# A change to a kernel

A Trainium2 kernel in raw Bass for eight cores. Each change is traced through the code before it is run; then its result is given, and at the end why.

## The inputs

From the reference program:

~~~python
D_MODEL = 1024
BATCH = 1
SEQ = 1024
DEPTH = 1
DEC_BATCH = 8
DEC_SEQ = 8
PAST_LEN = 8192
PAGE_SIZE = 128
D_MIX = D_MODEL
D_RG = D_MIX // 2
D_SG = D_MIX - D_RG
RG_HEADS = 8
RG_HEAD_DIM = D_RG // RG_HEADS
SG_HEADS = 8
SG_HEAD_DIM = D_SG // SG_HEADS
CHUNK = 128
CONV_W = 4
LRU_C = 8.0
D_FF = 4 * D_MODEL
D_IN = 2 * D_RG + 2 * D_SG
EPS = 1e-6
kernel_name = 'hymba_rglru_gmlp_decoder_step'
_drawn_inputs = setup_inputs
def setup_inputs(seed: int = 0) -> dict:
    key = jax.random.key(seed)
    ks = jax.random.split(key, 32)
    f32 = jnp.float32
    def nrm(k, shape, scale):
        return jax.random.normal(k, shape, f32) * scale
    p_lru = jax.random.uniform(ks[12], (DEPTH, D_RG), f32, 0.9, 0.999)
    return {
        'x_prompt': nrm(ks[0], (BATCH, SEQ, D_MODEL), 1.0),
        'x_sample': nrm(ks[1], (DEC_BATCH, DEC_SEQ, D_MODEL), 1.0),
        'c_prompt': nrm(ks[2], (BATCH, D_MODEL), 1.0),
        'c_sample': nrm(ks[3], (DEC_BATCH, D_MODEL), 1.0),
        'state_conv': nrm(ks[4], (DEPTH, DEC_BATCH, CONV_W - 1, D_RG), 1.0),
        'state_rglru': nrm(ks[5], (DEPTH, DEC_BATCH, D_RG), 0.5),
        'w_ada': nrm(ks[6], (DEPTH, D_MODEL, 6 * D_MODEL), 0.5 * D_MODEL ** -0.5),
        'b_ada': nrm(ks[7], (DEPTH, 6 * D_MODEL), 0.1),
        'g_mix': 1.0 + nrm(ks[8], (DEPTH, D_MODEL), 0.1),
        'g_ffn': 1.0 + nrm(ks[9], (DEPTH, D_MODEL), 0.1),
        'w_in': nrm(ks[10], (DEPTH, D_MODEL, D_IN), D_MODEL ** -0.5),
        'conv_w': nrm(ks[11], (DEPTH, CONV_W, D_RG), CONV_W ** -0.5),
        'conv_b': nrm(ks[13], (DEPTH, D_RG), 0.02),
        'w_ra': nrm(ks[14], (DEPTH, RG_HEADS, RG_HEAD_DIM, RG_HEAD_DIM), RG_HEAD_DIM ** -0.5),
        'b_ra': nrm(ks[15], (DEPTH, RG_HEADS, RG_HEAD_DIM), 0.02),
        'w_ri': nrm(ks[16], (DEPTH, RG_HEADS, RG_HEAD_DIM, RG_HEAD_DIM), RG_HEAD_DIM ** -0.5),
        'b_ri': nrm(ks[17], (DEPTH, RG_HEADS, RG_HEAD_DIM), 0.02),
        'lru_l': jnp.log(p_lru) - jnp.log1p(-p_lru),
        'ln_v_g': 1.0 + nrm(ks[18], (DEPTH, D_SG), 0.1),
        'ln_v_b': nrm(ks[19], (DEPTH, D_SG), 0.02),
        'w_s': nrm(ks[20], (DEPTH, SG_HEADS, CHUNK, CHUNK), 0.5 * CHUNK ** -0.5),
        'b_s': 1.0 + nrm(ks[21], (DEPTH, SG_HEADS, CHUNK), 0.1),
        'g_rg': 1.0 + nrm(ks[22], (DEPTH, D_RG), 0.1),
        'g_sg': 1.0 + nrm(ks[23], (DEPTH, D_SG), 0.1),
        'w_out': nrm(ks[24], (DEPTH, D_MIX, D_MODEL), D_MIX ** -0.5),
        'w_ff1': nrm(ks[25], (DEPTH, D_MODEL, D_FF), D_MODEL ** -0.5),
        'w_ff2': nrm(ks[26], (DEPTH, D_FF, D_MODEL), D_FF ** -0.5),
        'g_final': 1.0 + nrm(ks[27], (D_MODEL,), 0.1),
    }
def setup_inputs(seed=0):
    import zlib
    import numpy as np
    out = dict(_drawn_inputs(seed))
    spreads = {}
    factors = {'b_ra': 8.0, 'b_ri': 8.0, 'ln_v_g': 7.918, 'ln_v_b': 8.0}
    for name, (base, spread) in spreads.items():
        noise = np.random.default_rng([zlib.crc32(name.encode()), seed]).standard_normal(out[name].shape)
        drawn = base * np.exp(spread * noise) if base else spread * noise
        out[name] = __import__('jax').numpy.asarray(drawn.astype(out[name].dtype))
    for name, factor in factors.items():
        out[name] = (out[name] * factor).astype(out[name].dtype)
    return out
~~~

## The kernel

This version passes the check below. Parts that the changes do not touch are left out, as marked.

~~~python
from contextlib import ExitStack
import numpy as np
import concourse.bass as bass
import concourse.mybir as mybir
from concourse.bass_utils import run_bass_kernel_spmd
F32 = mybir.dt.float32
ALU = mybir.AluOpType
ACT = mybir.ActivationFunctionType
CORES = 8
P = 128
D = 1024
KD = D // P
SEQ = 1024
CHUNK = SEQ // CORES
TB = 8
OWN = CHUNK + TB
TOK = SEQ + TB
OWN0 = TOK - OWN
D_RG = D_SG = D // 2
JB = D_RG // P
D_FF = 4 * D
CONV_W = 4
HALO = CONV_W - 1
HEADS, HD = 8, 64
# ... lines 25 to 27 left out
SMP0 = SMP_HALO + HALO
ROW_W = SMP0 + TB + 2
# ... lines 30 to 33 left out
assert sum(n for _, n in SCAN_GROUPS) == SCAN_W and ROW_W >= SCAN_W + HALO
GROUPS = [(0, 344), (344, 344), (688, 346)]
SS_GROUPS = [(SEQ, TB), (0, 512), (512, 512)]
EXT = OWN + 2
LAST_PROMPT = SEQ - GROUPS[2][0]
N_ADA = 6 * KD
C_BADA, C_GMIX, C_GFFN, C_GFIN = 0, N_ADA, N_ADA + KD, N_ADA + 2 * KD
# ... lines 41 to 49 left out
ADA, TILES, STRIPS = 12, 4, 4
# ... lines 51 to 71 left out
ROW_STEPS, ROWS_X = 2, 3
V_NORMED = 8
def plan_banks():
# ... lines 75 to 78 left out
    def groups(name, banks):
        for g, bank in enumerate(banks):
            take((name, g), bank)
    def take_all(*takes):
        for name, bank in takes:
            take(name, bank)
# ... lines 85 to 93 stand in the diff
    groups("gr1", (4, 5, 6))
    groups("gi1", (7, 3, 4))
    take("adaR4", 5)
    groups("xr3", (0, 1, 2))
    take_all(("v0", 6), ("v1", 7), ("adaR5", 3))
    groups("gr2", (4, 5, 0))
    groups("gi2", (1, 2, 4))
    take_all(("u0", 6), ("u1", 7), ("vt", 5), ("vts", 0), ("adaR6", 3))
    groups("gr3", (1, 2, 4))
    groups("gi3", (5, 0, 1))
    take_all(("mixs", 2), ("mix", 3), ("adaR7", 4), ("adaR8", 0), ("ss_sg", 2), ("adaR9", 1))
    groups("out", (5, 6, 7))
    take_all(("ss_rg", 2), ("adaR10", 0), ("adaR11", 1), ("ss_x1", 2))
    groups("y", (0, 1, 2))
    take("ss_y", 7)
    return use
USE = plan_banks()
# ... lines 111 to 121 stand in the diff
    ln_d = dram("ln", [P, 2, D_SG])
    y_d = dram("y", [P, KD, OWN], "ExternalOutput")
    v_d = dram("v", [P, JB, OWN], "ExternalOutput")
    tails_d = dram("tails", [P, JB, 8], "ExternalOutput")
    with ExitStack() as ctx:
        sem = lambda name: ctx.enter_context(nc.semaphore(name))
        psum = [ctx.enter_context(nc.psum_tensor(f"bank{b}", [P, 512], F32)) for b in range(8)]
# ... lines 129 to 136 left out
        def new(name, shape, dt=F32):
            return at(name, shape, space(int(np.prod(shape))), dt)
# ... lines 139 to 141 left out
        w_xr = at("w_xr_sb", [2, KD, D_RG // 2], off_xr)
        off_hm = space(KD * (TOK + 2))
        hm = at("hm", [KD, TOK + 2], off_hm)
        over_w_xr, over_hm = at("over_w_xr", [PIECE], off_xr), at("over_hm", [2, PIECE], off_hm)
        slots = [ring[:, n, :] for n in range(RING)] + [over_w_xr[:, :], over_hm[:, 0, :], over_hm[:, 1, :]]
        rstd_x = new("rstd_x", [TOK])
        off_t = [space(ROWS_X * ROW_W)] + [space(2 * ROW_W) for _ in range(4)]
        row = at("row", [ROWS_X, ROW_W], off_t[0])
        xc, rr, ig, aa = (at(n, [2, ROW_W], o) for n, o in zip(("xc", "rr", "ig", "aa"), off_t[1:]))
        squares_x = [t[:, b, 0:TOK] for t in (rr, aa) for b in range(2)] + [ig[:, 1, 0:TOK]]
        ss_x = ig[:, 0, 0:TOK]
        sq_x = lambda k: squares_x[(k - 1) % 5] if k > 0 else ss_x
# ... lines 154 to 160 left out
        x1 = new("x1", [KD, OWN])
        RG = new("RG", [JB, OWN])
        vT = new("vT", [JB, OWN])
        SG = new("SG", [JB, OWN])
        off_v_tok = space(2 * D_SG)
        v_tok = at("v_tok", [2, D_SG], off_v_tok)
        sq_sg = at("sq_sg", [JB, OWN], off_v_tok)
        sq_rg = new("sq_rg", [JB, OWN])
# ... lines 169 to 174 stand in the diff
        gates = new("gates_sb", [2, JB, P])
        wsT = new("wsT", [HEADS, CHUNK])
        bs = new("bs_sb", [JB, OWN])
        ln = new("ln_sb", [2, D_SG])
        ones = new("ones", [P])
        ada_t = new("ada_t", [2, P])
        ident = new("ident", [P])
        eps = new("eps", [1])
        tails = new("tails_sb", [JB, 8])
        rs = new("rs", [5, OWN])
        shift = new("shift", [4 * JB, 2])
        bn, mv, v_std = new("bn", [2, 6]), new("mv", [2, 2]), new("v_std", [2])
        lam = new("lam", [7, JB])
        decay, decay_n = new("decay", [JB]), new("decay_n", [JB])
        full = [sem(f"bank{b}_full") for b in range(8)]
# ... lines 190 to 199 stand in the diff
            y_full x2_done y_ready""".split()
        S = {n: sem(n) for n in names}
        slot_of = lambda name: SLOT[AT[name]]
# ... lines 203 to 208 stand in the diff
            kind, i = name
            if kind == "ada":
                when_full(eng, f"adaR{i}")
            elif kind == "out":
                when_full(eng, ("out", 1 + i))
            elif kind == "ff":
                eng.wait_ge(S["ff2_done"], i + 1)
            else:
                when_full(eng, f"{kind}1")
        def claim(pe, name):
            bank, turn = USE[name]
            if turn > 0:
                pe.wait_ge(free[bank], turn)
            return psum[bank]
        def when_full(eng, name):
            bank, turn = USE[name]
            eng.wait_ge(full[bank], turn + 1)
            return psum[bank]
        def when_read(eng, name):
            bank, turn = USE[name]
            eng.wait_ge(free[bank], turn + 1)
        full_of = lambda name: full[USE[name][0]]
        free_of = lambda name: free[USE[name][0]]
# ... lines 232 to 237 left out
        T_XR, T_YG, T_V, T_U = (JB * i for i in range(4))
        block = ctx.enter_context(nc.Block())
        @block.sync
        def _(sp):
            def load(i):
                before = [n for n in range(i) if SLOT[n] == SLOT[i]]
                if before:
                    piece_read(sp, ORDER[before[-1]])
                elif SLOT[i] == RING:
                    when_full(sp, ("xr3", 2))
                elif SLOT[i] > RING:
                    when_full(sp, "u1")
                to = slots[SLOT[i]]
                if ORDER[i][0] != "ff":
                    sp.dma_start(to, pieces_d[i]).then_inc(slot_in[SLOT[i]], 16)
                else:
                    half = PIECE // 2
# ... lines 255 to 274 stand in the diff
            sp.dma_start(wsT[:], ws_d).then_inc(S["ws_in"], 16)
            sp.dma_start(ln[:], ln_d).then_inc(S["ln_in"], 16)
            sp.dma_start(bs[:], bs_d).then_inc(S["bs_in"], 16)
            for i in range(7, len(ORDER)):
                load(i)
            for h in range(2):
                sp.wait_ge(S["y_ready"], h + 1)
                sp.dma_start(y_d[:, 4 * h:4 * h + 4, :], y_out[:, 4 * h:4 * h + 4, :]).then_inc(S["y_stored"], 16)
            sp.wait_ge(S["y_stored"], 32)
            sp.wait_ge(S["v_stored"], 16)
            sp.wait_ge(S["tails_stored"], 16)
        @block.gpsimd
        def _(pool):
# ... lines 288 to 290 left out
            g.memset(ident[:], 0.0).then_inc(S["consts_set"], 1)
# ... lines 292 to 295 left out
            def halo(j):
                if j >= ROWS_X:
                    pool.wait_ge(S["term_done"], j - ROWS_X + 1)
                g.memset(row[:, j % ROWS_X, 0:HALO], 0.0).then_inc(S["halo_done"], 1)
                g.memset(row[:, j % ROWS_X, SMP0 + TB:ROW_W], 0.0).then_inc(S["halo_done"], 1)
                g.tensor_copy(row[:, j % ROWS_X, SMP_HALO:SMP0], par[:, C_STATE + HALO * j:C_STATE + HALO * j + HALO]
                              ).then_inc(S["halo_done"], 1)
            def keep_rows(j):
                pool.wait_ge(S["row_step"], ROW_STEPS * (j + 1))
                g.tensor_copy(tails[:, j, 0:HALO], row[:, j % ROWS_X, SMP_HALO - HALO:SMP_HALO])
                g.tensor_copy(tails[:, j, HALO:2 * HALO], row[:, j % ROWS_X, SMP0 + TB - HALO:SMP0 + TB]).then_inc(S["row_kept"], 1)
            def gate_input(j):
                b = j % 2
                when_read(pool, (f"gi{j}", 2))
                g.tensor_tensor(ig[:, b, 0:SCAN_W], ig[:, b, 0:SCAN_W], xc[:, b, 0:SCAN_W], ALU.mult
                                ).then_inc(S["ix_done"], 1)
            def keep_state(j):
                b = j % 2
                pool.wait_ge(S["scan_done"], j + 1)
                g.tensor_copy(tails[:, j, 6:7], rr[:, b, SEQ - 1:SEQ])
                g.tensor_copy(tails[:, j, 7:8], rr[:, b, SCAN_SMP + TB - 1:SCAN_SMP + TB]).then_inc(S["h_tail"], 1)
            g.tensor_copy(hm[:, :, SEQ:TOK], par[:, C_XS:C_XS + KD * TB].rearrange("p (k t) -> p k t", k=KD)
# ... lines 318 to 326 stand in the diff
            keep_rows(2)
            gate_input(0)
            gate_input(1)
# ... lines 330 to 342 left out
            for i in range(3):
                o0, o1 = 3 * i, min(3 * i + 3, KD)
                pool.wait_ge(S["x1_done"], o1)
                g.tensor_tensor(sq_own[:, o0:o1, :], x1[:, o0:o1, :], x1[:, o0:o1, :], ALU.mult).then_inc(S["x_out_sq"], 1)
        @block.tensor
# ... lines 348 to 356 stand in the diff
                    for e in range(STRIPS):
                        last = mm(bank[32 * e:32 * e + 32, 0:P], silu[:, k, :], w[:, k, e, :],
# ... lines 359 to 377 stand in the diff
                bank = claim(pe, ("ss_x", i))
                mm(bank[:, 0:n], ones[:], ss_x[:, c:c + n], start=True, stop=True).then_inc(full_of(("ss_x", i)), 1)
            def gate_products(j, q):
                if j == 0 and q == 0:
                    pe.wait_ge(S["gates_in"], 16)
                pe.wait_ge(S["tap_done"], HALO * (j + 1))
                name = ("gr", "gi")[q]
                for i, (c, n) in enumerate(SCAN_GROUPS):
                    bank = claim(pe, (f"{name}{j}", i))
                    mm(bank[:, 0:n], gates[:, q, j, :], xc[:, j % 2, c:c + n], start=True, stop=True
                       ).then_inc(full_of((f"{name}{j}", i)), 1)
# ... lines 389 to 394 stand in the diff
                    o = 2 * h + q
                    for k in range(KD):
                        last = mm(bank[:, EXT * q:EXT * q + EXT], w[:, k, P * o:P * o + P], hm[:, k, OWN0:TOK + 2],
                                  start=k == 0, stop=k == KD - 1)
                last.then_inc(full_of(f"{name}{h}"), 1)
            def v_by_token(use, c, n):
                pe.wait_ge(S["v_done"], 2 * JB)
                bank = claim(pe, use)
                for j in range(JB):
                    last = nc.tensor.transpose(bank[0:n, P * j:P * j + P], vT[:, j, c:c + n], ident[:])
                last.then_inc(full_of(use), 1)
            def mix_tokens(use, i, n):
# ... lines 407 to 409 left out
                for h in range(HEADS):
                    e, j = h % 2, h // 2
                    last = mm(bank[HD * e:HD * e + HD, n * j:n * j + n], v_tok[0:n, i, HD * h:HD * h + HD],
                              wsT[0:n, h, 0:n], start=True, stop=True)
                last.then_inc(full_of(use), 1)
            def sum_own(use, squares, tiles, ready):
                bank = claim(pe, use)
                for k in range(tiles):
                    if k in ready:
                        pe.wait_ge(*ready[k])
                    last = mm(bank[:, 0:OWN], ones[:], squares[:, k, :], start=k == 0, stop=k == tiles - 1)
# ... lines 421 to 440 stand in the diff
                gate_products(j, 0)
                gate_products(j, 1)
            ada_rows(4)
# ... lines 444 to 446 left out
            ada_rows(5)
# ... lines 448 to 462 left out
            def project_out(k0, ready, o0=0, o1=KD):
                pe.wait_ge(ready, JB)
                for o in range(o0, o1):
# ... lines 466 to 471 left out
                    for k in range(k0, k0 + JB):
                        last = mm(bank[:, OWN * (o % 3):OWN * (o % 3) + OWN], w[:, k, P * (o % 4):P * (o % 4) + P],
                                  merged[:, k, :], start=k == JB and o % 3 == 0, stop=k == JB - 1, skip_group_check=True)
                    if k0 == 0 and (o % 3 == 2 or o == KD - 1):
                        last.then_inc(full_of(("out", o // 3)), 1)
# ... lines 477 to 482 left out
            def ff_in(b):
# ... lines 484 to 494 left out
                for c, k in order:
# ... lines 496 to 498 left out
                    last = mm(psum[3 + b % 2][:, EXT * c:EXT * c + EXT], w[:, k, P * c:P * c + P], hf[:, k, :],
                              start=k == 0 and (b > 0 or c == 0), stop=k == KD - 1, skip_group_check=b == 0)
                last.then_inc(S["ff1_done"], 1)
            def ff_out(b):
# ... lines 503 to 507 left out
                for o in range(KD):
# ... lines 509 to 511 left out
                    for c in range(2):
                        last = mm(psum[i][:, OWN * q:OWN * q + OWN], w[:, c, P * o:P * o + P],
                                  hidden[:, b % 2, c, :], start=b == 0 and c == 0 and q == 0,
                                  stop=final and c == 1, skip_group_check=True)
                    if final:
                        last.then_inc(S["y_full"], 1)
                if not final:
                    last.then_inc(S["ff2_done"], 1)
# ... lines 520 to 527 left out
        def _(act):
            s = nc.scalar
            act.dma_start(par[:], par_d).then_inc(S["par_in"], 16)
            act.wait_ge(S["cond_in"], 16)
# ... lines 532 to 559 stand in the diff
            def gate_values(j):
                b = j % 2
                if j >= 2:
                    act.wait_ge(S["rg_done"], j - 1)
                    act.wait_ge(S["h_tail"], j - 1)
                for name, dst, bias in (("gr", rr, C_BRA), ("gi", ig, C_BRI)):
                    for i, (c, n) in enumerate(SCAN_GROUPS):
                        bank = when_full(act, (f"{name}{j}", i))
                        s.activation(dst[:, b, c:c + n], bank[:, 0:n], ACT.Sigmoid, bias=par_at(bias + j)
                                     ).then_inc(free_of((f"{name}{j}", i)), 1)
            def decays(j):
# ... lines 571 to 573 left out
                act.wait_ge(S["lam_step"], LAM_STEPS)
# ... lines 575 to 579 left out
                act.wait_ge(S["row_kept"], j + 1)
                act.wait_ge(S["tap_done"], HALO * (j + 1))
                s.activation(row[:, j % ROWS_X, 0:SCAN_W], aa[:, b, 0:SCAN_W], ACT.Square).then_inc(S["act_chain"], 1)
            def roots(j):
                act.wait_ge(S["a_kept"], 3 * j + 3)
                s.activation(row[:, j % ROWS_X, 0:SCAN_W], row[:, j % ROWS_X, 0:SCAN_W], ACT.Sqrt).then_inc(S["root_done"], 1)
# ... lines 586 to 593 left out
            def square_rg(j):
                act.wait_ge(S["rg_done"], j + 1)
                s.activation(sq_rg[:, j, :], RG[:, j, :], ACT.Square).then_inc(S["rg_sq"], 1)
# ... lines 597 to 609 left out
            for i, (r, use) in enumerate(((P, "vt"), (TB, "vts"))):
                bank = when_full(act, use)
                s.activation(v_tok[0:r, i, :], bank[0:r, 0:D_SG], ACT.Copy).then_inc(free_of(use), 1)
# ... lines 613 to 618 left out
            def root(use, n, d):
                bank = when_full(act, use)
                s.activation(rs[:, n, :], bank[:, 0:OWN], ACT.Sqrt, bias=eps[:], scale=1.0 / d).then_inc(free_of(use), 1)
            act.wait_ge(S["sg_done"], 2 * JB)
            s.activation(sq_sg[:], SG[:], ACT.Square).then_inc(S["sg_sq"], 1)
# ... lines 624 to 627 left out
            root("ss_rg", N_RG, D_RG)
            def squares(i):
                act.wait_ge(S["x2_done"], min(3 * i + 3, KD))
                s.activation(sq_own[:, 3 * i:min(3 * i + 3, KD), :], x1[:, 3 * i:min(3 * i + 3, KD), :], ACT.Square
# ... lines 632 to 638 stand in the diff
            for i in range(3):
                squares(i)
            root("ss_y", N_Y, D)
        @block.vector
        def _(dve):
            v = nc.vector
            v.memset(silu[:, :, 2:32], 0.0).then_inc(S["silu_ready"], 1)
            dve.wait_ge(S["silu_step"], 1)
            v.tensor_tensor(silu[:, :, 0:2], silu[:, :, 0:2], cond[:], ALU.mult).then_inc(S["silu_ready"], 1)
            dve.wait_ge(S["par_in"], 16)
            def add_square(k):
                dve.wait_ge(S["x_sq"], k + 1)
                if k > 1:
                    dve.wait_ge(S["x_sq_added"], k - 1)
                v.tensor_tensor(ss_x, ss_x, sq_x(k), ALU.add).then_inc(S["x_sq_added"], 1)
            def add_bias(i):
                bank = when_full(dve, f"adaR{i}")
                turned = ada_t[:, i % 2, :]
                v.transpose(turned, bank[:, 0:P]).then_inc(free_of(f"adaR{i}"), 1)
                when_read(dve, f"adaR{i}")
                v.tensor_tensor(ada[:, 4 * i:4 * i + TILES, :],
                                turned.rearrange("p (m r) -> p m r", m=TILES)[:, :, 0:2],
                                par[:, C_BADA + 4 * i:C_BADA + 4 * i + TILES].unsqueeze(2).to_broadcast([P, TILES, 2]),
                                ALU.add).then_inc(S["ada_ready"], 1)
                dve.wait_ge(S["ada_ready"], i + 1)
            def gain(dst, m, c, k0, k1):
                v.scalar_tensor_tensor(dst[:, k0:k1, :], ada[:, m:m + k1 - k0, :], 1.0,
                                       par[:, c + k0:c + k1].unsqueeze(2).to_broadcast([P, k1 - k0, 2]), ALU.add, ALU.mult
# ... lines 667 to 682 stand in the diff
            v.scalar_tensor_tensor(lam[:, 0, :], raw_l, -1.0, raw_l, ALU.mult, ALU.max).then_inc(S["lam_step"], 1)
            steps = [1]
            def step(ins):
                steps[0] += 1
                ins.then_inc(S["lam_step"], 1)
                dve.wait_ge(S["lam_step"], steps[0])
            u, num, s1, s2, ser, low = (lam[:, i, :] for i in (1, 2, 3, 4, 5, 6))
            dve.wait_ge(S["lam_exp"], 1)
# ... lines 691 to 693 left out
            step(v.tensor_tensor(s2, s1, s1, ALU.mult))
            step(v.tensor_scalar(ser, s2, 1.0 / 17.0, None, ALU.mult))
            for d in (15, 13, 11, 9, 7, 5, 3):
                step(v.scalar_tensor_tensor(ser, ser, 1.0 / d, s2, ALU.add, ALU.mult))
            step(v.scalar_tensor_tensor(ser, ser, 1.0, s1, ALU.add, ALU.mult))
            step(v.tensor_scalar(low, raw_l, 0.0, None, ALU.min))
            step(v.scalar_tensor_tensor(low, ser, -2.0, low, ALU.mult, ALU.add))
# ... lines 701 to 718 stand in the diff
                    bank = when_full(dve, (f"xr{j}", i))
                    c, n = GROUPS[i][0], GROUPS[i][1] if i < 2 else LAST_PROMPT
# ... lines 721 to 728 stand in the diff
                    v.tensor_scalar(row[:, j % ROWS_X, c:c + w], row[:, j % ROWS_X, c:c + w], shift[:, T_XR + j, n:n + 1], None, ALU.add
                                    ).then_inc(S["row_step"], 1)
            def scale_pair(name, h, dst, tile, scaled):
                dve.wait_ge(S["own_rstd"], 1)
                bank = pair(when_full(dve, f"{name}{h}"))
                v.tensor_copy(shift[:, tile + 2 * h:tile + 2 * h + 2, :], bank[:, :, OWN:EXT])
                v.tensor_tensor(dst[:, 2 * h:2 * h + 2, :], bank[:, :, 0:OWN],
                                rs[:, N_X, :].unsqueeze(1).to_broadcast([P, 2, OWN]), ALU.mult
                                ).then_inc(free_of(f"{name}{h}"), 1)
                when_read(dve, f"{name}{h}")
                dve.sem_inc(scaled, 1)
            def mask_row(j):
                dve.wait_ge(S["row_step"], ROW_STEPS * (j + 1))
                before = by_chunk(row[:, j % ROWS_X, :])[:, :, 0:HALO]
                v.tensor_tensor(before, before, par[:, C_KEEP:C_KEEP + CORES].unsqueeze(2).to_broadcast([P, CORES, HALO]),
                                ALU.mult).then_inc(S["row_masked"], 1)
            def taps(j):
                b = j % 2
                dve.wait_ge(S["row_masked"], j + 1)
                if j >= 2:
                    dve.wait_ge(S["ix_done"], j - 1)
                v.tensor_scalar(xc[:, b, 0:SCAN_W], row[:, j % ROWS_X, 0:SCAN_W], par_at(C_CW + CONV_W * j), par_at(C_CB + j),
                                ALU.mult, ALU.add).then_inc(S["first_tap_done"], 1)
                dve.wait_ge(S["first_tap_done"], j + 1)
                for k in range(1, CONV_W):
                    if k > 1:
                        dve.wait_ge(S["tap_done"], HALO * j + k - 1)
                    v.scalar_tensor_tensor(xc[:, b, 0:SCAN_W], row[:, j % ROWS_X, k:k + SCAN_W], par_at(C_CW + CONV_W * j + k),
                                           xc[:, b, 0:SCAN_W], ALU.mult, ALU.add).then_inc(S["tap_done"], 1)
            def scan_input(j):
                b = j % 2
                dve.wait_ge(S["act_chain"], 2 * j + 2)
                v.scalar_tensor_tensor(row[:, j % ROWS_X, 0:SCAN_W], row[:, j % ROWS_X, 0:SCAN_W], 1.0, rr[:, b, 0:SCAN_W],
                                       ALU.add, ALU.mult).then_inc(S["q_done"], 1)
                first_a = by_chunk(aa[:, b, :])[:, :, 0]
                v.tensor_tensor(first_a, first_a, par[:, C_KEEP:C_KEEP + CORES], ALU.mult).then_inc(S["a_kept"], 1)
                dve.wait_ge(S["q_done"], j + 1)
                first_q = by_chunk(row[:, j % ROWS_X, :])[:, :, 0]
                v.tensor_tensor(first_q, first_q, par[:, C_START:C_START + CORES], ALU.max).then_inc(S["a_kept"], 1)
# ... lines 768 to 780 left out
            def gate_branch(j):
                b = j % 2
                dve.wait_ge(S["scan_done"], j + 1)
                dve.wait_ge(S["gelu_done"], 2 * (j + 1))
                v.tensor_tensor(RG[:, j, 0:CHUNK], RG[:, j, 0:CHUNK], rr[:, b, SEQ - CHUNK:SEQ], ALU.mult)
                v.tensor_tensor(RG[:, j, CHUNK:OWN], RG[:, j, CHUNK:OWN], rr[:, b, SCAN_SMP:SCAN_SMP + TB], ALU.mult
# ... lines 787 to 798 stand in the diff
            scan_input(0)
            scan_input(1)
            for j in range(2):
                scan(j)
                gate_branch(j)
# ... lines 804 to 809 stand in the diff
            scan_input(2)
            for h in range(2):
                scale_pair("u", h, SG, T_U, S["u_scaled"])
            for i, (r, use) in enumerate(((P, "vt"), (TB, "vts"))):
                when_read(dve, use)
# ... lines 815 to 821 left out
            for i, r in enumerate((P, TB)):
                v.tensor_scalar(v_tok[0:r, i, :], v_tok[0:r, i, :], mv[0:r, i, 0:1], v_std[0:r, i:i + 1],
                                ALU.subtract, ALU.mult).then_inc(S["v_norm"], 1)
            dve.wait_ge(S["ln_in"], 16)
            for q, op in enumerate((ALU.mult, ALU.add)):
                for i, r in enumerate((P, TB)):
                    dve.wait_ge(S["v_norm"], 2 * q + i + 3)
                    v.tensor_tensor(v_tok[0:r, i, :], v_tok[0:r, i, :], ln[0:r, q, :], op).then_inc(S["v_norm"], 1)
# ... lines 830 to 833 left out
            for use, c, n in (("mixs", CHUNK, TB), ("mix", 0, CHUNK)):
                bank = when_full(dve, use)
                v.tensor_tensor(bs[:, :, c:c + n], bank[:, 0:JB * n].rearrange("p (j t) -> p j t", j=JB),
                                bs[:, :, c:c + n], ALU.add).then_inc(free_of(use), 1)
# ... lines 838 to 840 left out
            for j in range(JB):
                for c, t0, t1 in ((0, 0, CHUNK), (1, CHUNK, OWN)):
                    v.scalar_tensor_tensor(SG[:, j, t0:t1], SG[:, j, t0:t1], shift[:, T_U + j, c:c + 1], bs[:, j, t0:t1],
                                           ALU.add, ALU.mult).then_inc(S["sg_done"], 1)
# ... lines 845 to 852 left out
            def residual(src, o, gate, done):
                for c, t0, t1 in ((0, 0, CHUNK), (1, CHUNK, OWN)):
                    ins = v.scalar_tensor_tensor(x1[:, o, t0:t1], src[:, t0:t1], ada[:, gate + o, c:c + 1],
                                                 x1[:, o, t0:t1], ALU.mult, ALU.add)
                ins.then_inc(done, 1)
# ... lines 858 to 867 left out
            add_bias(9)
            gain(gain_f, SC_F + 4, C_GFFN, 4, 8)
            inverse("ss_rg", N_RG)
            dve.wait_ge(S["rg_done"], JB)
            normalise(RG, C_GRG, N_RG, 0, S["rg_gained"])
# ... lines 873 to 879 stand in the diff
                for o in range(o0, o1):
                    residual(bank[:, OWN * (o - o0):OWN * (o - o0) + OWN], o, GT_M, S["x1_done"])
                dve.wait_ge(S["x1_done"], o1)
                v.tensor_tensor(hf[:, o0:o1, CHUNK:OWN], x1[:, o0:o1, CHUNK:OWN],
                                gain_f[:, o0:o1, 1:2].to_broadcast([P, o1 - o0, TB]), ALU.mult).then_inc(S["hf_own_smp"], 1)
            add_bias(10)
            add_bias(11)
            dve.sem_inc(free_of(("out", 2)), 1)
            inverse("ss_x1", N_X1)
            for b in range(FF_BLOCKS):
# ... lines 890 to 903 left out
                v.scalar_tensor_tensor(hidden[:, b % 2, :, :], h, 0.0, h, ALU.max, ALU.mult).then_inc(S["hidden_done"], 1)
# ... lines 905 to 909 left out
            for k in range(KD):
                v.tensor_scalar(y_out[:, k, :], x1[:, k, :], par_at(C_GFIN + k), None, ALU.mult).then_inc(S["gained"], 1)
            inverse("ss_y", N_Y)
            for h in range(2):
                dve.wait_ge(S["gained"], KD + 4 * h + 4)
                half = y_out[:, 4 * h:4 * h + 4, :]
                v.tensor_tensor(half, half, rs[:, N_Y, :].unsqueeze(1).to_broadcast([P, 4, OWN]), ALU.mult
                                ).then_inc(S["y_ready"], 1)
    return nc
def kernel(x_prompt, x_sample, c_prompt, c_sample, state_conv, state_rglru, w_ada, b_ada, g_mix, g_ffn, w_in, conv_w,
           conv_b, w_ra, b_ra, w_ri, b_ri, lru_l, ln_v_g, ln_v_b, w_s, b_s, g_rg, g_sg, w_out, w_ff1, w_ff2, g_final):
    asc = lambda t: np.ascontiguousarray(np.asarray(t))
# ... lines 922 to 933 stand in the diff
            pieces[n, :, 0:PIECE // 2] = ff1[:, :, 256 * i:256 * i + 256].reshape(P, -1)
            pieces[n, :, PIECE // 2:PIECE] = ff2[:, 2 * i:2 * i + 2, :].reshape(P, -1)
        elif kind == "ada":
            tile = w_ada0[:, :, 512 * i:512 * i + 512].reshape(P, KD, TILES, STRIPS, P // STRIPS)
            pieces[n] = tile.transpose(0, 1, 3, 2, 4).reshape(P, -1)
        else:
            pieces[n] = wide[kind][:, :, 512 * i:512 * i + 512].reshape(P, -1)
    gates = np.zeros((P, 2, JB, P), np.float32)
# ... lines 942 to 945 left out
    ws = asc(w_s[0]).transpose(2, 0, 1)
    heads = np.repeat(asc(b_s[0]), HD, axis=0).reshape(JB, P, CHUNK).transpose(1, 0, 2)
    bs = np.concatenate([heads, heads[:, :, 0:TB]], axis=2)
    ln = np.stack([np.repeat(asc(t), P, axis=0) for t in (ln_v_g, ln_v_b)], axis=1)
# ... lines 950 to 952 left out
    in_maps = []
    for core in range(CORES):
# ... lines 955 to 957 left out
        x[SEQ:TOK] = asc(x_sample[core])
        x_t = x.T.reshape(KD, P, TOK).transpose(1, 0, 2)
        start = np.zeros((P, CORES), np.float32)
        start[:, CORES - 1 - core] = 1.0
        keep = np.ones((P, CORES), np.float32)
        keep[:, CORES - 1 - core] = 0.0
        par = np.concatenate(shared + [
# ... lines 965 to 972 stand in the diff
    v = [tokens(r[c]["v"]) for c in range(CORES)]
    tails = [tokens(r[c]["tails"]) for c in range(CORES)]
    last = CORES - 1
    return (np.concatenate([t[0:CHUNK] for t in y])[None], np.stack([t[CHUNK:OWN] for t in y]),
            tails[last][None, None, 0:HALO], tails[last][None, 6:7], v[last][None, None, 0:CHUNK],
            np.stack([t[HALO:2 * HALO] for t in tails])[None], np.stack([t[7] for t in tails])[None],
            np.stack([t[CHUNK:OWN] for t in v])[None])
~~~

## The check

Each version is built for the chip and then run in the instruction-level simulator with its race detector on. The run must end, and the outputs must be finite and agree with the reference within bounds. A version can fail by a data race, a semaphore race, a deadlock, NaN or inf, wrong values, a read of memory that it has not written, or a refusal by the build. The simulator fills memory that was never written with NaN and refuses most reads of bytes that still belong to an earlier tile.

## Change 1, to the kernel above

~~~diff
--- before.py
+++ after.py
@@ -85,9 +85,9 @@
     take("adaR0", 6)
     groups("xr0", (0, 1, 2))
     groups("xr1", (3, 4, 5))
-    take_all(("adaR1", 7), ("adaR2", 6), ("adaR3", 7))
-    groups("ss_x", (6, 7, 6))
-    take_all(("yg0", 7), ("yg1", 6))
+    take_all(("adaR1", 7), ("adaR2", 6))
+    groups("ss_x", (7, 6, 7))
+    take_all(("adaR3", 6), ("yg0", 7), ("xr_shift", 6), ("yg1", 6))
     groups("xr2", (0, 1, 2))
     groups("gr0", (3, 4, 5))
     groups("gi0", (6, 7, 3))
@@ -111,11 +111,11 @@
 def build_program():
     nc = bass.Bass("TRN2", target_bir_lowering=False)
     dram = lambda name, shape, kind="ExternalInput": nc.dram_tensor(name, shape, F32, kind=kind).ap()
-    x_d = dram("x", [P, KD, SEQ])
+    x_d = dram("x", [KD // 2, P, 2, SEQ])
     cond_d = dram("cond", [P, KD, 2])
     par_d = dram("par", [P, N_PAR])
     pieces_d = dram("pieces", [len(ORDER), P, PIECE])
-    w_xr_d = dram("w_xr", [2, P, KD, D_RG // 2])
+    w_xr_d = [dram("w_xr_first", [KD // 2, P, 2, D_RG // 2]), dram("w_xr_second", [P, KD, D_RG // 2])]
     gates_d = dram("gates", [P, 2, JB, P])
     ws_d = dram("ws", [P, HEADS, CHUNK])
     bs_d = dram("bs", [P, JB, OWN])
@@ -169,6 +169,7 @@
         par = new("par_sb", [N_PAR])
         cond = new("cond_sb", [KD, 2])
         silu = new("silu", [KD, 32])
+        shm = new("shm", [KD, 32])
         ada = new("ada", [N_ADA, 2])
         gain_m = new("gain_m", [KD, 2])
         gain_f = new("gain_f", [KD, 2])
@@ -190,10 +191,10 @@
         free = [sem(f"bank{b}_free") for b in range(8)]
         slot_in = [sem(f"slot_in{s}") for s in range(SLOTS)]
         slot_in_out = [sem(f"slot_in_out{s}") for s in range(SLOTS)]
-        x_in = [sem(f"x_in{i}") for i in range(KD // 2)]
+        x_in = [sem(f"x_in{k}") for k in (0, 1, 3, 5, 7)]
         w_xr_in = [sem(f"w_xr_in{i}") for i in range(KD // 2 + 1)]
         names = """cond_in par_in gates_in ws_in bs_in ln_in v_stored y_stored tails_stored consts_set ws_masked silu_step
-            silu_ready x_sq x_sq_added x_rstd x_scaled_even x_scaled_odd own_rstd row_step x1_copied smp_placed ada_ready gain_ready hm_smp lam_step lam_exp halo_done row_kept row_masked first_tap_done tap_done
+            silu_ready x_sq x_sq_added x_rstd x_scaled_even x_scaled_odd own_rstd row_step x1_copied smp_placed shm_cleared sh_placed xr_shift_ready ada_ready gain_ready hm_smp lam_step lam_exp halo_done row_kept row_masked first_tap_done tap_done
             ix_done decay_done act_chain q_done a_kept root_done term_done seeded scan_done rg_done h_tail v_stat
             v_std_done v_norm yg_scaled gelu_done v_scaled v_done u_scaled sg_done sg_sq rg_sq x_out_sq rs_done
             rg_gained sg_gained x1_done gained hf_own_smp hf_shift ff1_done ff_step hidden_done ff2_done
@@ -203,6 +204,8 @@
         turn_of = lambda name: SLOT[:AT[name]].count(slot_of(name))
         def piece(name):
             return slots[slot_of(name)].rearrange("p (k n) -> p k n", k=KD)
+        def x_landed(eng, k):
+            eng.wait_ge(x_in[(k + 1) // 2], 16)
         def piece_landed(eng, name):
             eng.wait_ge(slot_in[slot_of(name)], 16 * (turn_of(name) + 1))
         def piece_read(eng, name):
@@ -255,20 +258,29 @@
                     sp.dma_start(to[:, 0:half], pieces_d[i, :, 0:half]).then_inc(slot_in[SLOT[i]], 16)
                     sp.dma_start(to[:, half:PIECE], pieces_d[i, :, half:PIECE]
                                  ).then_inc(slot_in_out[SLOT[i]], 16)
-            def load_w_xr(part, h, k0, k1):
-                sp.dma_start(w_xr[:, h, k0:k1], w_xr_d[h, :, k0:k1]).then_inc(w_xr_in[part], 16)
-            def load_x(i):
-                sp.dma_start(hm[:, 2 * i:2 * i + 2, 0:SEQ], x_d[:, 2 * i:2 * i + 2, :]).then_inc(x_in[i], 16)
+            def load_w_xr(part):
+                if part < KD // 2:
+                    sp.dma_start(w_xr[:, 0, 2 * part:2 * part + 2], w_xr_d[0][part]).then_inc(w_xr_in[part], 16)
+                else:
+                    sp.dma_start(w_xr[:, 1], w_xr_d[1]).then_inc(w_xr_in[part], 16)
+            def load_x(k0, k1):
+                sp.dma_start(hm[:, k0:k1, 0:SEQ], x_d[k0 // 2, :, k0 % 2:k0 % 2 + k1 - k0]).then_inc(x_in[k1 // 2], 16)
             sp.dma_start(cond[:], cond_d).then_inc(S["cond_in"], 16)
-            for i in range(3):
-                load(i)
-                load_x(i)
-                load_w_xr(i, 0, 2 * i, 2 * i + 2)
-            load_x(3)
-            load_w_xr(3, 0, 6, 8)
+            load(0)
+            load_x(0, 1)
+            load_w_xr(0)
+            load_x(1, 2)
+            load_x(2, 4)
+            load_w_xr(1)
+            load(1)
+            load_x(4, 6)
+            load_w_xr(2)
+            load_x(6, 8)
+            load_w_xr(3)
+            load(2)
             load(3)
             load(4)
-            load_w_xr(4, 1, 0, KD)
+            load_w_xr(4)
             sp.dma_start(gates[:], gates_d).then_inc(S["gates_in"], 16)
             load(5)
             load(6)
@@ -318,9 +330,11 @@
                           ).then_inc(S["smp_placed"], 1)
             for j in range(ROWS_X):
                 halo(j)
+            g.memset(shm[:], 0.0).then_inc(S["shm_cleared"], 1)
             pool.wait_ge(S["smp_placed"], 1)
             for i in range(KD // 2):
-                pool.wait_ge(x_in[i], 16)
+                x_landed(pool, 2 * i)
+                x_landed(pool, 2 * i + 1)
                 g.tensor_copy(x1[:, 2 * i:2 * i + 2, :], hm[:, 2 * i:2 * i + 2, OWN0:TOK]).then_inc(S["x1_copied"], 1)
             keep_rows(0)
             keep_rows(1)
@@ -348,9 +362,10 @@
         def _(pe):
             mm = nc.tensor.matmul
             pe.wait_ge(S["consts_set"], 4)
-            pe.wait_ge(S["silu_ready"], 2)
             def ada_rows(i):
                 bank = claim(pe, f"adaR{i}")
+                if i == 0:
+                    pe.wait_ge(S["silu_ready"], 2)
                 piece_landed(pe, ("ada", i))
                 w = slots[slot_of(("ada", i))].rearrange("p (k e n) -> p k e n", k=KD, e=STRIPS)
                 for k in range(KD):
@@ -359,19 +374,31 @@
                                   start=k == 0, stop=k == KD - 1)
                 last.then_inc(full_of(f"adaR{i}"), 1)
             def conv_input(js, ks, groups=(0, 1, 2)):
+                if js[0] >= 2:
+                    pe.wait_ge(S["sh_placed"], 4)
                 for k in ks:
                     pe.wait_ge(w_xr_in[k // 2 if js[0] < 2 else 4], 16)
                     pe.wait_ge(S["x_scaled_odd" if k % 2 else "x_scaled_even"], k // 2 + 1)
-                    if 2 in groups:
-                        pe.wait_ge(S["hm_smp"], 2 * (k // 2) + 2)
                     for j in js:
                         for i in groups:
                             c, n = GROUPS[i]
+                            if i == 2:
+                                pe.wait_ge(S["hm_smp"], k // 2 + 1)
+                                n = n if j >= 2 else n - 2
                             bank = claim(pe, (f"xr{j}", i)) if k == 0 else psum[USE[f"xr{j}", i][0]]
                             ins = mm(bank[:, 0:n], w_xr[:, j // 2, k, P * (j % 2):P * (j % 2) + P], hm[:, k, c:c + n],
                                      start=k == 0, stop=k == KD - 1)
                             if k == KD - 1:
                                 ins.then_inc(full_of((f"xr{j}", i)), 1)
+            def shift_rows():
+                bank = claim(pe, "xr_shift")
+                pe.wait_ge(S["sh_placed"], 4)
+                for k in range(KD):
+                    w = w_xr[:, 0, k, :].rearrange("p (j e n) -> p e j n", j=2, e=STRIPS)
+                    for e in range(STRIPS):
+                        last = mm(bank[32 * e:32 * e + 32, 0:64].rearrange("p (j n) -> p j n", j=2), shm[:, k, :], w[:, e],
+                                  start=k == 0, stop=k == KD - 1)
+                last.then_inc(full_of("xr_shift"), 1)
             def sum_x(i):
                 pe.wait_ge(S["x_sq_added"], KD - 1)
                 c, n = SS_GROUPS[i]
@@ -389,6 +416,7 @@
             def project_pair(name, h):
                 if h == 0:
                     piece_landed(pe, (name, 0))
+                    pe.wait_ge(S["sh_placed"], 4)
                 w = piece((name, 0))
                 bank = claim(pe, f"{name}{h}")
                 for q in range(2):
@@ -421,20 +449,24 @@
                 last.then_inc(full_of(use), 1)
             def own_input(k):
                 conv_input((0, 1), (k,))
+            def keep_busy(n):
+                for _ in range(n):
+                    mm(psum[7][:, 0:P], ident[:], ident[:], start=True, stop=True)
+            keep_busy(28)
             ada_rows(0)
-            own_input(0)
+            keep_busy(10)
+            for k in range(3):
+                own_input(k)
             ada_rows(1)
-            own_input(1)
-            own_input(2)
+            for k in range(3, 7):
+                own_input(k)
             ada_rows(2)
-            for k in range(3, 6):
-                own_input(k)
-            ada_rows(3)
             for i in range(3):
                 sum_x(i)
-            own_input(6)
+            ada_rows(3)
             own_input(7)
             project_pair("yg", 0)
+            shift_rows()
             project_pair("yg", 1)
             conv_input((2,), range(KD))
             for j in range(2):
@@ -532,28 +564,25 @@
             s.activation(silu[:, :, 0:2], cond[:], ACT.Sigmoid).then_inc(S["silu_step"], 1)
             act.wait_ge(S["lam_step"], 1)
             s.activation(lam[:, 1, :], lam[:, 0, :], ACT.Exp, scale=-1.0).then_inc(S["lam_exp"], 1)
-            def square_x(i):
-                act.wait_ge(x_in[i], 16)
+            def square_x(k):
+                x_landed(act, k)
                 act.wait_ge(S["smp_placed"], 1)
-                for k in (2 * i, 2 * i + 1):
-                    if k > 5:
-                        act.wait_ge(S["x_sq_added"], k - 5)
-                    s.activation(sq_x(k), hm[:, k, 0:TOK], ACT.Square).then_inc(S["x_sq"], 1)
+                if k > 5:
+                    act.wait_ge(S["x_sq_added"], k - 5)
+                s.activation(sq_x(k), hm[:, k, 0:TOK], ACT.Square).then_inc(S["x_sq"], 1)
             def scale_odd(i):
                 k = 2 * i + 1
                 act.wait_ge(S["x1_copied"], i + 1)
                 act.wait_ge(S["x_sq"], k + 1)
-                act.wait_ge(S["gain_ready"], i + 1)
+                act.wait_ge(S["gain_ready"], k // 4 + 1)
                 s.activation(hm[:, k, 0:SEQ], hm[:, k, 0:SEQ], ACT.Copy, scale=gain_m[:, k, 0:1]
                              ).then_inc(S["x_scaled_odd"], 1)
-            for i in range(3):
-                square_x(i)
+            for i in range(4):
+                square_x(2 * i)
+                square_x(2 * i + 1)
                 scale_odd(i)
-            square_x(3)
             act.wait_ge(S["consts_set"], 2)
             for i, (c, n) in enumerate(SS_GROUPS):
-                if i == 2:
-                    scale_odd(3)
                 bank = when_full(act, ("ss_x", i))
                 s.activation(rstd_x[:, c:c + n], bank[:, 0:n], ACT.Sqrt, bias=eps[:], scale=1.0 / D
                              ).then_inc(free_of(("ss_x", i)), 1)
@@ -632,7 +661,7 @@
                              ).then_inc(S["x_out_sq"], 1)
             act.wait_ge(S["h_tail"], JB)
             for k in range(KD):
-                act.wait_ge(S["gain_ready"], 5 if k < 4 else 6)
+                act.wait_ge(S["gain_ready"], 3 if k < 4 else 4)
                 act.wait_ge(S["x1_done"], k + 1)
                 s.activation(hf[:, k, 0:CHUNK], x1[:, k, 0:CHUNK], ACT.Copy, scale=gain_f[:, k, 0:1]).then_inc(S["gained"], 1)
             root("ss_x1", N_X1, D)
@@ -667,16 +696,22 @@
                                        ).then_inc(S["gain_ready"], 1)
             def mixer_gain(i):
                 add_bias(i)
-                gain(gain_m, 4 * i, C_GMIX, 2 * i, 2 * i + 2)
-                v.tensor_copy(hm[:, 2 * i:2 * i + 2, TOK:TOK + 2], ada[:, 4 * i + 2:4 * i + 4, :]).then_inc(S["hm_smp"], 1)
+                gain(gain_m, 4 * i, C_GMIX, 4 * i, 4 * i + 4)
+            def mixer_shift(i):
+                add_bias(i)
+                k = 4 * i - KD
+                v.tensor_copy(hm[:, k:k + 4, TOK:TOK + 2], ada[:, 4 * i:4 * i + 4, :]).then_inc(S["sh_placed"], 1)
+                dve.wait_ge(S["shm_cleared"], 1)
+                v.tensor_copy(shm[:, k:k + 4, 0:2], ada[:, 4 * i:4 * i + 4, :]).then_inc(S["sh_placed"], 1)
             def scale_even(i):
                 k = 2 * i
-                dve.wait_ge(S["gain_ready"], i + 1)
+                dve.wait_ge(S["gain_ready"], k // 4 + 1)
                 dve.wait_ge(S["x1_copied"], i + 1)
-                dve.wait_ge(S["x_sq"], k + 2)
+                dve.wait_ge(S["x_sq"], k + 1)
                 v.tensor_scalar(hm[:, k, 0:SEQ], hm[:, k, 0:SEQ], gain_m[:, k, 0:1], None, ALU.mult
                                 ).then_inc(S["x_scaled_even"], 1)
                 both = hm[:, k:k + 2, SEQ:TOK]
+                dve.wait_ge(S["x_sq"], k + 2)
                 v.tensor_tensor(both, both, gain_m[:, k:k + 2, 1:2].to_broadcast([P, 2, TB]), ALU.mult
                                 ).then_inc(S["hm_smp"], 1)
             raw_l = par[:, C_LRU:C_LRU + JB]
@@ -701,18 +736,37 @@
             step(v.tensor_scalar(decay[:], low, LRU_C, None, ALU.mult))
             step(v.tensor_scalar(decay_n[:], low, -LRU_C, None, ALU.mult))
             assert steps[0] == LAM_STEPS
-            for i, adds in enumerate(((1,), (2, 3), (4, 5, 6, 7))):
-                mixer_gain(i)
-                scale_even(i)
-                for k in adds:
-                    add_square(k)
-            mixer_gain(3)
+            mixer_gain(0)
+            scale_even(0)
+            add_square(1)
+            scale_even(1)
+            for k in (2, 3):
+                add_square(k)
+            mixer_gain(1)
+            scale_even(2)
+            for k in (4, 5):
+                add_square(k)
             scale_even(3)
-            for i, (c, n) in enumerate(SS_GROUPS):
+            for k in (6, 7):
+                add_square(k)
+            mixer_shift(2)
+            def invert_x(i):
+                c, n = SS_GROUPS[i]
                 when_read(dve, ("ss_x", i))
                 v.reciprocal(rstd_x[:, c:c + n], rstd_x[:, c:c + n]).then_inc(S["x_rstd"], 1)
+            invert_x(0)
+            invert_x(1)
+            mixer_shift(3)
+            invert_x(2)
             dve.wait_ge(S["x_rstd"], 3)
             v.tensor_copy(rs[:, N_X, :], rstd_x[:, OWN0:TOK]).then_inc(S["own_rstd"], 1)
+            def turn_shift():
+                bank = when_full(dve, "xr_shift")
+                v.transpose(ada_t[:, 0, 0:64], bank[:, 0:64]).then_inc(free_of("xr_shift"), 1)
+                when_read(dve, "xr_shift")
+                v.tensor_copy(shift[:, T_XR:T_XR + 2, :], ada_t[:, 0, 0:64].rearrange("p (j r) -> p j r", j=2)[:, :, 0:2]
+                              ).then_inc(S["xr_shift_ready"], 1)
+                dve.wait_ge(S["xr_shift_ready"], 1)
             def row_in(j):
                 dve.wait_ge(S["halo_done"], 3 * j + 3)
                 for i in range(3):
@@ -721,8 +775,11 @@
                     ins = v.tensor_tensor(row[:, j % ROWS_X, PROMPT0 + c:PROMPT0 + c + n], bank[:, 0:n], rstd_x[:, c:c + n], ALU.mult)
                     if i < 2:
                         ins.then_inc(free_of((f"xr{j}", i)), 1)
-                v.tensor_tensor(row[:, j % ROWS_X, SMP0:SMP0 + TB], bank[:, n:n + TB], rstd_x[:, SEQ:TOK], ALU.mult)
-                v.tensor_copy(shift[:, T_XR + j, :], bank[:, n + TB:n + TB + 2]).then_inc(free_of((f"xr{j}", 2)), 1)
+                ins = v.tensor_tensor(row[:, j % ROWS_X, SMP0:SMP0 + TB], bank[:, n:n + TB], rstd_x[:, SEQ:TOK], ALU.mult)
+                if j >= 2:
+                    ins = v.tensor_copy(shift[:, T_XR + j, :], bank[:, n + TB:n + TB + 2])
+                ins.then_inc(free_of((f"xr{j}", 2)), 1)
+            def shift_row(j):
                 for i in range(3):
                     when_read(dve, (f"xr{j}", i))
                 for n, (c, w) in enumerate(((PROMPT0, SEQ), (SMP0, TB))):
@@ -787,12 +844,16 @@
                                 ).then_inc(S["rg_done"], 1)
             for j in range(2):
                 row_in(j)
+            turn_shift()
+            for j in range(2):
+                shift_row(j)
                 mask_row(j)
             taps(0)
             for h in range(2):
                 scale_pair("yg", h, RG, T_YG, S["yg_scaled"])
             taps(1)
             row_in(2)
+            shift_row(2)
             mask_row(2)
             taps(2)
             add_bias(4)
@@ -804,6 +865,7 @@
             for h in range(2):
                 scale_pair("v", h, vT, T_V, S["v_scaled"])
             row_in(3)
+            shift_row(3)
             mask_row(3)
             taps(3)
             add_bias(5)
@@ -873,7 +935,7 @@
             dve.wait_ge(S["h_tail"], JB)
             dve.wait_ge(S["ada_ready"], 10)
             v.tensor_copy(hf[:, :, OWN:EXT], ada[:, SH_F:SH_F + KD, :]).then_inc(S["hf_shift"], 1)
-            dve.wait_ge(S["gain_ready"], 6)
+            dve.wait_ge(S["gain_ready"], 4)
             for i in range(3):
                 o0, o1 = 3 * i, min(3 * i + 3, KD)
                 bank = when_full(dve, ("out", i))
@@ -922,12 +984,13 @@
     cols = lambda t: asc(t).reshape(-1, P).T
     by_rows = lambda w: asc(w).reshape(-1, P, w.shape[-1]).transpose(1, 0, 2)
     w_in0, w_out0 = by_rows(w_in[0]), by_rows(w_out[0])
-    tiles = [t for k in range(0, KD, 2) for t in (KD + k, KD + k + 1, k, k + 1)] + list(range(2 * KD, N_ADA))
+    tiles = list(range(KD, 2 * KD)) + list(range(KD)) + list(range(2 * KD, N_ADA))
     w_ada0 = by_rows(w_ada[0]).reshape(P, KD, N_ADA, P)[:, :, tiles].reshape(P, KD, -1)
     ff1, ff2 = by_rows(w_ff1[0]), by_rows(w_ff2[0])
     wide = {"out": w_out0, "yg": w_in0[:, :, D_RG:2 * D_RG], "u": w_in0[:, :, 2 * D_RG:2 * D_RG + D_SG],
             "v": w_in0[:, :, 2 * D_RG + D_SG:]}
     w_xr = asc(w_in0[:, :, 0:D_RG].reshape(P, KD, 2, D_RG // 2).transpose(2, 0, 1, 3))
+    w_xr_first = asc(w_xr[0].reshape(P, KD // 2, 2, D_RG // 2).transpose(1, 0, 2, 3))
     pieces = np.empty((len(ORDER), P, PIECE), np.float32)
     for n, (kind, i) in enumerate(ORDER):
         if kind == "ff":
@@ -965,8 +1028,8 @@
             asc(state_conv[0, core]).reshape(HALO, JB, P).transpose(2, 1, 0).reshape(P, -1), cols(state_rglru[0, core]),
             keep, start, x_t[:, :, SEQ:TOK].reshape(P, -1)], axis=1)
         cond = np.stack([cols(c_prompt[0]), cols(c_sample[core])], axis=2)
-        in_maps.append({"x": asc(x_t[:, :, 0:SEQ]), "cond": asc(cond), "par": asc(par),
-                        "pieces": pieces, "w_xr": w_xr, "gates": gates, "ws": asc(ws), "bs": asc(bs), "ln": asc(ln)})
+        in_maps.append({"x": asc(x_t[:, :, 0:SEQ].reshape(P, KD // 2, 2, SEQ).transpose(1, 0, 2, 3)), "cond": asc(cond), "par": asc(par),
+                        "pieces": pieces, "w_xr_first": w_xr_first, "w_xr_second": asc(w_xr[1]), "gates": gates, "ws": asc(ws), "bs": asc(bs), "ln": asc(ln)})
     r = run_bass_kernel_spmd(build_program(), in_maps, core_ids=list(range(CORES))).results
     tokens = lambda t: t.transpose(2, 1, 0).reshape(t.shape[2], -1)
     y = [tokens(r[c]["y"]) for c in range(CORES)]
~~~

### Trace

1. The diff, hunk by hunk.
- `plan_banks`: banks 6 and 7 are re-dealt; `adaR3` moves behind `ss_x`, and `xr_shift` is new.
- DRAM: `x_d` becomes four pair blocks; `w_xr_d` becomes a list of two tensors.
- SBUF: `shm` [8, 32] is new.
- Semaphores: `x_in` goes from four to five (named for k = 0, 1, 3, 5, 7); `shm_cleared`, `sh_placed` and `xr_shift_ready` are new.
- `x_landed` is a new helper.
- SP: new load order, `load_x(k0, k1)`, `load_w_xr(part)`.
- Pool: clears `shm`; x1 copies wait through `x_landed`.
- PE: the `silu_ready` wait moves; `conv_input` drops two columns for j < 2; `shift_rows` and `keep_busy` are new; products are reordered.
- ACT: `square_x` works per k; `scale_odd` uses `gain_ready` by fours; later thresholds become 3 and 4.
- DVE: `mixer_gain`, `mixer_shift`, `scale_even`, `invert_x`, `turn_shift`, `row_in` and `shift_row`.
- Host: ada tile order and the input layouts.

2. Banks. Bank 6 is taken in the order adaR0, adaR2, ss_x1, adaR3, xr_shift, yg1; bank 7 as adaR1, ss_x0, ss_x2, yg0. PE issues ada0, ada1, ada2, sum_x 0/1/2, ada3, yg0, shift, yg1, which gives the same order in each bank. `claim` for adaR3 waits `free[6]` at 3: adaR0, adaR2 and ss_x1 supply those, so the turns agree.

3. `keep_busy` writes `psum[7][:, 0:P]` with no claim. Could it hit a bank being read? Both calls stand before `ada_rows(1)`, the first bank-7 turn, so no reader exists yet. `ident` is covered by `pe.wait_ge(S["consts_set"], 4)`, apart from left-out lines of its build. adaR1 begins with `start=k == 0`; the Trainium skill's PSUM page says matmuls start and complete in program order. Closed.

4. The x loads. The increments come from `.then_inc(x_in[k1 // 2], 16)`:
- `load_x(0, 1)`: `x_in[0]`, tile 0.
- `load_x(1, 2)`: `x_in[1]`, tile 1.
- `load_x(2, 4)`: `x_in[2]`, tiles 2 and 3.
- `load_x(4, 6)`: `x_in[3]`, tiles 4 and 5.
- `load_x(6, 8)`: `x_in[4]`, tiles 6 and 7.
The wait is `eng.wait_ge(x_in[(k + 1) // 2], 16)`. For k = 0..7 the index is 0, 1, 1, 2, 2, 3, 3, 4. Odd tiles and tile 0 match. Tile 2 waits for `x_in[1]`, which is tile 1's load; tile 4 waits for `x_in[2]`, and tile 6 for `x_in[3]`. Three waits name the preceding load.

5. Does another wait cover tile 2 on ACT? `square_x(2)` does `x_landed(act, 2)`, then `smp_placed`, then reads `hm[:, 2, 0:TOK]`; `if k > 5` does not apply. Before it on ACT are `square_x(0)`, `square_x(1)` and `scale_odd(0)`. `scale_odd(0)` waits `x1_copied` at 1, `x_sq` at 2 and `gain_ready` at 1.
- `x1_copied` 1 comes from Pool after `x_landed` of tiles 0 and 1 only.
- `gain_ready` 1 comes from DVE after adaR0, fed by `load(0)` and cond.
None of these depends on `x_in[2]`. Earlier ACT waits (`cond_in`, `lam_step`) do not either.

6. Could the queue order the two loads? `load_x(2, 4)` is issued after `load_x(1, 2)` on SP, so tile 1's completion precedes it in the wrong direction. The skill's DMA page says only the full completion increment shows that the data has landed. A write of `hm[:, 2, 0:SEQ]` and ACT's read of it therefore have no order.

7. The same for tile 4: ACT passes `x_in[2]` at `square_x(3)`, then `scale_odd(1)` waits `x1_copied` at 2 and `gain_ready` at 1. Pool's second copy waits tiles 2 and 3, which are `x_in[1]` and `x_in[2]`; nothing brings in `x_in[3]`. Tile 6: before it `scale_odd(2)` waits `x1_copied` at 3, whose Pool copy waits `x_landed` of tiles 4 and 5, so `x_in[3]`; `x_in[4]` is absent. `x_sq_added` at 1 adds nothing. All three even tiles are exposed.

8. Is Pool exposed as well? For i = 1 it waits `x_landed(2)` and `x_landed(3)`, which includes `x_in[2]`, before copying both tiles. For i = 2 and 3 the odd call covers the pair. DVE's `scale_even` waits `x1_copied` at i + 1, so it inherits the right load. Only the ACT squares are unprotected.

9. Deadlock among the reordered waits? `gain_ready` now reaches 2 from the mixer, one per four tiles; `own_input(2)` needs `scale_even(1)`, which needs gain 1, hence only ada0. `own_input(4)` needs gain 2, and `ada_rows(1)` has been issued by then. `square_x(7)` needs `x_sq_added` 2, given before `scale_even(3)` asks for `x_sq` 8. `sum_x` follows `ada_rows(2)`, so `mixer_shift(2)` does not block `invert_x(0)`. `mixer_shift(3)` waits for ada3, whose claim needs only ACT's ss_x1. No cycle appears; ORDER is left out.

10. Counts. `hm_smp` has one increment per pair, and `k // 2 + 1` matches. `sh_placed` has two per `mixer_shift`, 4 in all. The two later gains make `gain_ready` 3 and 4, as the new waits ask.

11. `shift_rows`: `shm` columns 2:32 are cleared by Pool, columns 0:2 by DVE after `shm_cleared`; all 4 `sh_placed` are waited. Output row 32e + r, column 32j + n turns under VectorE's 32×32 blocks into row 32e + n, column 32j + r; `[:, :, 0:2]` takes the two real columns. For j < 2, group 2 has n = 344, ending at hm column 1032; `row_in` reads 336 prompt and 8 sample columns of it. Closed.

12. Host: the tile order is scales 8..15, then shifts 0..7, matching `4 * i - KD` for i = 2, 3. The x and w_xr layouts match their slices.

13. Ranking. The missing order between the load of tile 2 and ACT's square is in the program on every schedule; tiles 4 and 6 repeat it. If ACT runs early enough, it would read bytes not yet written, so NaN or an unwritten read is the alternative face, depending on timing. The race detector should report the unordered DMA write and ACT read of `hm[:, 2, :]` first. Forecast: a data race.

Verdict before the run: it fails with a data race (chance of passing: 4 in 100).

### Result

The version read memory that it had not written, or went out of bounds.

~~~text
RuntimeError: Attempt to read data for sbuf tensor hm_45 (id: 8) accessed memory that's partially uninitialized
~~~

## Why change 1 failed

Another version passed the same check. Against the failing version:

~~~diff
--- before.py
+++ after.py
@@ -205,7 +205,7 @@
         def piece(name):
             return slots[slot_of(name)].rearrange("p (k n) -> p k n", k=KD)
         def x_landed(eng, k):
-            eng.wait_ge(x_in[(k + 1) // 2], 16)
+            eng.wait_ge(x_in[k // 2 + 1 if k > 0 else 0], 16)
         def piece_landed(eng, name):
             eng.wait_ge(slot_in[slot_of(name)], 16 * (turn_of(name) + 1))
         def piece_read(eng, name):
~~~

The even tiles from 2 on wait for the wrong load. `load_x` raises `x_in[k1 // 2]`, so `load_x(2, 4)` raises `x_in[2]`, `load_x(4, 6)` raises `x_in[3]` and `load_x(6, 8)` raises `x_in[4]`. `x_landed` waits on `x_in[(k + 1) // 2]`, which for k = 2, 4, 6 is index 1, 2, 3: the load issued before. So ACT's `square_x(2)` can reach `hm[:, 2, 0:TOK]` once tile 1 is in and the waits of `scale_odd(0)`, none of which names `x_in[2]`, have passed. Columns 0:SEQ can then still be unwritten while Pool has already filled SEQ:TOK, which fits "partially uninitialized". The message names `hm` but no instruction and no tile, so it does not show which of tiles 2, 4 and 6 was caught; the same index is at fault for each.

The repair's `k // 2 + 1 if k > 0 else 0` gives 0, 1, 2, 2, 3, 3, 4, 4 where k = 1 stays at 1, by 1 // 2 + 1. Every tile now waits for its own transfer, so the cause is cured. The kernel before the change waited `x_in[i]` for the same pair that load i brought.

A chip would be exposed too: the Trainium skill's DMA page says data has landed only when that transfer's full increment has arrived, so the square could take stale bytes. Not run on a chip.

The trace in hindsight. Steps 4 to 7 found the cause; the class was wrong. Step 13 went wrong: "The race detector should report the unordered DMA write and ACT read of `hm[:, 2, :]` first." It noted the unwritten read only as "the alternative face, depending on timing" and did not follow the first write. `load_x(2, 4)` is the first writer of those columns, and the simulator, as the message shows, refuses a read of memory that was not written; a read that arrives before its first write meets that check. For tile 4 the gap is plain: ACT needs only the load of tiles 2 and 3, their copy and the first gain.

Step 4's list `0, 1, 1, 2, 2, 3, 3, 4` recounts correctly. Step 12's "scales 8..15, then shifts 0..7" also agrees with `list(range(KD, 2 * KD)) + list(range(KD))`. Step 6's phrase "precedes it in the wrong direction" is loose: issue order does not make tile 1's completion prove tile 2's load. Step 11 misstates who clears `shm`: Pool's `g.memset(shm[:], 0.0)` clears all 32 columns, and DVE then writes the shifts into columns 0:2; its conclusion stands.

To carry over. When transfers are regrouped and semaphores renumbered, tabulate the semaphore raised and the one waited for each tile. If a wait names an earlier load and the missed transfer is the buffer's first writer, a read that arrives before that write meets the unwritten-read check ahead of a race report.
